# A change to a kernel

A Trainium2 kernel in Tile for eight cores. Each change is traced through the code before it is run; then its result is given, and at the end why.

## The inputs

From the reference program:

~~~python
D_MODEL = 1024
BATCH = 1
SEQ = 256
DEPTH = 2
N_HEADS = 16
HEAD_DIM = D_MODEL // N_HEADS
MOBA_BLOCK = 256
MOBA_TOPK = 3
Q_CHUNK = 32
ROPE_THETA = 10000.0
RWKV_HEAD = 64
RWKV_HEADS = D_MODEL // RWKV_HEAD
DECAY_LORA = 64
AAA_LORA = 64
GATE_LORA = 128
LNX_EPS = 64e-5
D_FF = ((8 * D_MODEL // 3 + 127) // 128) * 128
CONV_WIDTH = 3
N_MIXERS = 2
N_ATTN_LAYERS = (DEPTH + N_MIXERS - 1) // N_MIXERS
N_RWKV_LAYERS = DEPTH // N_MIXERS
RMS_EPS = 1e-6
kernel_name = 'moba_rwkv7_convffn_hybrid'
_first_inputs = setup_float32
_narrow_inputs = setup_float32
~~~

The reference program's inputs, by name, type and shape, before any split over the cores:

~~~text
x: bfloat16 [1, 256, 1024]
norm_mix: bfloat16 [2, 1024]
norm_ffn: bfloat16 [2, 1024]
norm_final: bfloat16 [1024]
attn_w_qkv: bfloat16 [1, 1024, 3072]
attn_w_o: bfloat16 [1, 1024, 1024]
rwkv_mu: bfloat16 [1, 6, 1024]
rwkv_w_rkv: bfloat16 [1, 3, 1024, 1024]
rwkv_w0: bfloat16 [1, 1024]
rwkv_w1: bfloat16 [1, 1024, 64]
rwkv_w2: bfloat16 [1, 64, 1024]
rwkv_a0: bfloat16 [1, 1024]
rwkv_a1: bfloat16 [1, 1024, 64]
rwkv_a2: bfloat16 [1, 64, 1024]
rwkv_g1: bfloat16 [1, 1024, 128]
rwkv_g2: bfloat16 [1, 128, 1024]
rwkv_k_k: bfloat16 [1, 1024]
rwkv_k_a: bfloat16 [1, 1024]
rwkv_r_k: bfloat16 [1, 16, 64]
rwkv_lnx_w: bfloat16 [1, 1024]
rwkv_lnx_b: bfloat16 [1, 1024]
rwkv_w_o: bfloat16 [1, 1024, 1024]
ffn_w_gate: bfloat16 [2, 1024, 2816]
ffn_w_up: bfloat16 [2, 1024, 2816]
ffn_conv_w: bfloat16 [2, 3, 2816]
ffn_conv_b: bfloat16 [2, 2816]
ffn_w_down: bfloat16 [2, 2816, 1024]
~~~

## The kernel

This version passes the check below. Parts that the changes do not touch are left out, as marked.

~~~python
import contextlib
import itertools
import math
import ml_dtypes
import numpy as np
import concourse.bass as bass
from concourse import mybir
BF = mybir.dt.bfloat16
F32 = mybir.dt.float32
HF = mybir.dt.float16
I32 = mybir.dt.int32
ALU = mybir.AluOpType
ACTF = mybir.ActivationFunctionType
AX = mybir.AxisListType
CORES = ("core_a", "core_b", "hbm")
S, D, FL = 256, 1024, 352
KT = 8
MT = ((0, 128), (128, 128), (256, 96))
HS = 64.0
XS = 16.0
KAPPA = math.exp(-0.5)
def input_shard_spec():
# ... lines 23 to 50 left out
    eye = np.eye(128, dtype=np.float32)
    i, j = p[:, None], p[None, :]
    causal = np.where(j > i, np.float32(-1e30), np.float32(0.0))
    same64 = (i // 64) == (j // 64)
# ... lines 55 to 68 left out
def kernel(tc, ins, outs):
    nc = tc.nc
    out = outs[0]
    V, A, G, T = nc.vector, nc.scalar, nc.gpsimd, nc.tensor
    cb_np, cnames, rope_np = _constants()
    with tc.sbuf_pool(name="w", bufs=1) as W, tc.psum_pool(name="ps", bufs=8) as PS:
        _body(tc, nc, ins, out, W, PS, V, A, G, T, cb_np, cnames, rope_np)
def _body(tc, nc, ins, out, W, PS, V, A, G, T, cb_np, cnames, rope_np):
    stack = contextlib.ExitStack()
    pools = [W]
    def phase(name):
        stack.close()
        pools[0] = stack.enter_context(tc.sbuf_pool(name=name, bufs=1, reuse_waits="tile"))
    def sb(name, shape, dt=BF, tag=None):
        return pools[0].tile(list(shape), dt, name=name, tag=tag or name)
    def wsb(name, shape, dt=BF, tag=None):
        return W.tile(list(shape), dt, name=name, tag=tag or name)
    def ps(name, dt=F32):
        return PS.tile([128, 512 if dt == F32 else 1024], dt, name=name, tag="ps")
    def mm(o, l, r, start=True, stop=True):
        return T.matmul(o, l, r, start=start, stop=stop)
    def act(o, i, f=ACTF.Copy, **k):
        return A.activation(o, i, f, **k)
    groups = [list(range(8))]
# ... lines 93 to 107 left out
    C = {n: cbt[:, k, :] for k, n in enumerate(cnames)}
    eye = eyeb[:]
# ... lines 110 to 117 left out
    def load_qkv(n):
        nc.sync.dma_start(
            out=wqkv[:, n, :, :],
            in_=ins["attn_w_qkv"][0, :, bass.ds(pid128 + n * D, 128)].rearrange("(j p) c -> p j c", p=128))
# ... lines 122 to 127 left out
    wo = [wsb("wo0", [128, KT, 128]), wsb("wo1", [128, KT, 128])]
# ... lines 129 to 135 left out
    def ld(out, in_, after=None):
        i = nc.sync.dma_start(out=out, in_=in_)
        if after is not None:
            tc.add_manual_dep(i.ins, after.ins.name,
                              mybir.DependencyInfo(mybir.DependencyClass.Sync, mybir.DependencyReason.DATA),
                              reason="pace the loads")
    def load_cb(after=None):
        ld(cbt[:], cb_d[:, 256:].rearrange("p (n c) -> p n c", c=128), after)
    def load_gu(l, after=None):
        ld(wg[l][:], ins["ffn_w_gate"][l, :, :].rearrange("(j p) c -> p j c", p=128), after)
        ld(wu[l][:], ins["ffn_w_up"][l, :, :].rearrange("(j p) c -> p j c", p=128), after)
    def load_down(l, after=None, ms=(0, 1, 2)):
        dv = ins["ffn_w_down"][l, :, :].rearrange("(r f) c -> f r c", r=8)
        for m in ms:
            o, w = MT[m]
            ld(wd[l][0:w, :, m, :], dv[o:o + w, :, :], after)
    def load_rkv(ns, after=None):
        for n in ns:
            c = (256, 128, 384)[n]
            ld(wall[:, :, c:c + 128], ins["rwkv_w_rkv"][0, n, :, :].rearrange("(j p) c -> p j c", p=128), after)
    def load_lora(after=None):
        for nme, c, n in (("rwkv_w1", 0, 64), ("rwkv_a1", 64, 64)):
            ld(wall[:, :, c:c + n], ins[nme][0, :, :].rearrange("(j p) c -> p j c", p=128), after)
    def load_g1(after=None):
        ld(wall[:, :, 512:640], ins["rwkv_g1"][0, :, :].rearrange("(j p) c -> p j c", p=128), after)
    def load_wo1(after=None):
        ld(wo[1][:], ins["rwkv_w_o"][0, :, :].rearrange("(j p) c -> p j c", p=128), after)
        ld(gfin[:], ins["norm_final"][bass.ds(pid128, 128)].partition_broadcast(128), after)
    vec = wsb("vec", [96, 128])
    vec2 = wsb("vec2", [8, FL])
# ... lines 166 to 168 left out
    NR = {}
    row = 0
    def vrow(name, ap, n):
        nonlocal row
        nc.gpsimd.dma_start(out=vec[row:row + n, :], in_=ap)
        NR[name] = row
        row += n
# ... lines 176 to 182 left out
    ld(xs[:], ins["x"][0, :, bass.ds(pid128, 128)].rearrange("(i p) c -> p i c", p=128))
    ld(wo[0][:], ins["attn_w_o"][0, :, :].rearrange("(j p) c -> p j c", p=128))
    ld(gv[0:1, :], ins["norm_ffn"][0:1, bass.ds(pid128, 128)])
    ld(gv[1:2, :], ins["norm_mix"][1:2, bass.ds(pid128, 128)])
    ld(gv[2:3, :], ins["norm_ffn"][1:2, bass.ds(pid128, 128)])
    load_lora()
    def load_mix(after):
        load_down(0, after, (1, 2))
        load_rkv((1,), after)
        load_cb(after)
        ld(l2[0:64, :], ins["rwkv_w2"][0, :, :], after)
        ld(l2[64:128, :], ins["rwkv_a2"][0, :, :], after)
        ld(g2[:], ins["rwkv_g2"][0, :, :], after)
        load_rkv((0,), after)
    e_attn = wsb("e_attn", [128, 2, 8, 128], HF)
    e_h = [wsb(f"e_h{k}", [128, 2, 8, 128], HF) for k in range(3)]
    e_ss = [wsb(f"e_ss{k}", [8, S]) for k in range(3)]
    e_act = [[wsb(f"e_act{l}_{m}", [128, 8, S], HF) for m in range(3)] for l in range(2)]
    e_z = wsb("e_z", [128, 2, 8, 128], HF)
    e_fin = wsb("e_fin", [128, 2, 8, 65], F32)
    shared = [e_attn, e_fin, e_z] + e_h + e_ss + e_act[0] + e_act[1]
    with tc.collective(replica_groups=groups, shared_outs=[t[:] for t in shared], sems=21) as cc:
        sems = list(cc.sems)
        stack2 = contextlib.ExitStack()
        stack2.enter_context(tc.manual_schedule(
            engines={mybir.EngineType.PE, mybir.EngineType.Activation, mybir.EngineType.DVE, mybir.EngineType.Pool}))
        def send(dst, src, pat):
            s = sems.pop(0)
            inc = cc.remote_dma_broadcast_einops(dst, src, remote_sem=s, repeat=pat)
            cc.wait_inc(s, inc, acquire=[dst])
        def ag(dst, src):
            send(dst, src, "R p f -> S p R f")
# ... lines 215 to 218 left out
        V.memset(cst[:, 3:4], math.log(HS))
        def rsqrt(o, i, eps, scale=1.0, post=None):
            act(o, i, ACTF.Ln, scale=scale, bias=cst[:, eps:eps + 1])
            if post is None:
                act(o, o, ACTF.Exp, scale=-0.5)
            else:
                act(o, o, ACTF.Exp, scale=-0.5, bias=post)
        A.preload_act_table_set("natural_log_exp_and_others")
        wcount = itertools.count()
        zt = wsb("zt", [128, S], HF)
        V.memset(zt[:], 0.0)
        def warm(n, w=S):
            p = ps(f"warm{next(wcount)}")
            return [mm(p[:, 0:w], zt[:, 0:128], zt[:, 0:w]) for _ in range(n)]
        warm(10)
        V.memset(zc[:, 0, :], 0.0)
        ones = wsb("ones", [8, 128])
        V.memset(ones[:], 1.0)
        onesd = wsb("onesd", [128, 1])
        V.memset(onesd[:], 1.0 / D)
        nmt = ps("nmt", BF)
        T.transpose(nmt[:, 0:8], nmr[:], eyeb[0:8, 0:8])
        nm0 = wsb("nm0", [128, 8], F32)
        V.tensor_scalar(out=nm0[:], in0=nmt[:, 0:8], scalar1=1.0 / XS, scalar2=None, op0=ALU.mult)
        V.tensor_copy(eyef[:], eyeb[:])
        V.tensor_copy(eyeh[:], eyeb[:])
        gsel = wsb("gsel", [128, 3], F32)
        vc = wsb("vc", [128, 96], F32)
        vc2 = wsb("vc2", [128, 24], F32)
        def columns():
            vt = ps("vt", BF)
            T.transpose(vt[:, 0:96], vec[:], eye[0:96, 0:96])
            V.tensor_copy(vc[:], vt[:, 0:96])
            vt2 = ps("vt2", BF)
            for m, (o, w) in enumerate(MT):
                T.transpose(vt2[0:w, 8 * m:8 * m + 8], vec2[:, o:o + w], eye[0:8, 0:8])
            V.tensor_copy(vc2[:, 0:16], vt2[:, 0:16])
            V.tensor_copy(vc2[0:96, 16:24], vt2[0:96, 16:24])
            pgv = ps("pgv", BF)
            T.transpose(pgv[:, 0:4], gv[:], eye[0:4, 0:4])
            V.tensor_scalar(out=gsel[:], in0=pgv[:, 0:3], scalar1=1.0 / HS, scalar2=None, op0=ALU.mult)
        def col(name, k=0, n=1, p=128):
            return vc[0:p, NR[name] + k:NR[name] + k + n]
# ... lines 262 to 269 left out
        def turn(i):
            for k in range(KT):
                T.transpose(x3[2 if i == 1 and k > 4 else i][:, k, :], x_sb[:, i, k * 128:(k + 1) * 128], eyeb[:])
        def xin(i, k, n):
            V.tensor_tensor(out=xT[:, k:k + n, i * 128:(i + 1) * 128], in0=x3[i][:, k:k + n, :],
                            in1=nm0[:, k:k + n].unsqueeze(2).to_broadcast([128, n, 128]), op=ALU.mult)
        def rotate(n):
            V.tensor_copy(wrot[:, n, :, :].rearrange("p k (h x f) -> p (k h) x f", h=2, x=2),
                          wqkv[:, n, :, :].rearrange("p k (h x f) -> p (k h) x f", h=2, x=2)[:, :, ::-1, :])
# ... lines 279 to 299 left out
        def qmm(p, w, i):
            for k in range(KT):
                mm(p[:, 128 * i:128 * i + 128], w[:, k, :], xT[:, k, 128 * i:128 * i + 128],
                   i == 0 and k == 0, i == 1 and k == KT - 1)
        def roped(n):
            sc_ = 0.125 if n == 0 else 1.0
            V.scalar_tensor_tensor(out=rt1[:, n, :], in0=pq[n][:, 0:S], scalar=sc_, in1=rpr[:, 0, :], op0=ALU.mult, op1=ALU.mult)
            V.scalar_tensor_tensor(out=rt2[:, n, :], in0=prt[n][:, 0:S], scalar=sc_, in1=rpr[:, 1, :], op0=ALU.mult, op1=ALU.mult)
            V.tensor_tensor(out=qr[:, n, :], in0=rt1[:, n, :], in1=rt2[:, n, :], op=ALU.add)
# ... lines 309 to 342 left out
        def rowmax(n):
            w = 128 * (n // 2 + 1)
            V.tensor_reduce(out=nmx[:, n:n + 1], in_=sc[n][:, 0:w], axis=AX.X, op=ALU.max, negate=True)
            pr[n] = sb(f"pr{n}", [128, w], HF)
            act(pr[n][:], sc[n][:, 0:w], ACTF.Exp, bias=nmx[:, n:n + 1], accum_out=sm[:, n:n + 1])
        def diag(n, eng=V):
            V.reciprocal(rsm[:, n:n + 1], sm[:, n:n + 1])
            dgn[n] = sb(f"dgn{n}", [128, 128], HF)
            eng.tensor_scalar(out=dgn[n][:], in0=eyeh[:], scalar1=rsm[:, n:n + 1], scalar2=1.0, op0=ALU.mult, op1=ALU.mult)
        pt = [ps("pt0"), ps("pt10"), ps("pt11")]
        pT = [sb("pT0", [128, 2, 128], HF), sb("pT1", [128, 2, 2, 128], HF)]
# ... lines 354 to 360 left out
        rowmax(3)
        warm(8)
        for h in range(2):
            mm(pt[0][:, 128 * h:128 * h + 128], pr[h][:], dgn[h][:])
        V.tensor_copy(pT[0][:], pt[0][:, 0:S].rearrange("p (h t) -> p h t", h=2))
        diag(2)
        warm(3)
        for h in range(2):
            hp = slice(64 * h, 64 * h + 64)
            mm(po[0][hp, 0:128], vv[:, 0, hp], pT[0][:, h, :])
        act(aT[:, 0, :], po[0][:, 0:128])
        ag(e_attn[:, 0], aT[:, 0, :])
        diag(3)
        for h in range(2):
# ... lines 375 to 377 left out
            if h == 0:
                act(pT[1][:, h], src)
                warm(1)
            else:
                V.tensor_copy(pT[1][:, h], src)
                load_down(0, j, (0,))
                warm(2)
        for h in range(2):
            hp = slice(64 * h, 64 * h + 64)
            mm(po[1][hp, 0:128], vv[:, 0, hp], pT[1][:, h, 0, :], True, False)
            mm(po[1][hp, 0:128], vv[:, 1, hp], pT[1][:, h, 1, :], False, True)
        V.tensor_copy(aT[:, 1, :], po[1][:, 0:128])
        ag(e_attn[:, 1], aT[:, 1, :])
        columns()
        hf = [wsb(f"hf{k}", [128, S], F32) for k in range(3)]
        def emit_h(k, ph, gcol, halves=None):
            hb = wsb(f"hb{k}", [128, 2, 128], HF, tag="hb")
            sq = wsb(f"sq{k}", [128, 2, 128], tag="sq")
            for i in range(2):
                if halves is not None:
                    halves(i)
                act(hb[:, i, :], ph[i][:, 0:128], ACTF.Copy, scale=gcol)
                ag(e_h[k][:, i], hb[:, i, :])
                act(sq[:, i, :], ph[i][:, 0:128], ACTF.Square)
                V.tensor_copy(hf[k][:, 128 * i:128 * i + 128], ph[i][:, 0:128])
            warm(4)
            pss = ps(f"pss{k}")
            mm(pss[0:1, 0:S], onesd[:], sq[:].rearrange("p i t -> p (i t)"))
            ssb = wsb(f"ssb{k}", [1, S], tag="ssb")
            V.tensor_copy(ssb[:], pss[0:1, 0:S])
            send(e_ss[k][:], ssb[:], "R p f -> S (R p) f")
        def rstd(k):
            prs = ps(f"prs{k}")
            mm(prs[:, 0:S], ones[:], e_ss[k][:])
            r = wsb(f"rstd{k}", [128, S], F32)
            rsqrt(r[:], prs[:, 0:S], 0, post=cst[:, 3:4])
            return r
        dgs = {}
        def conv_taps(l):
            dgs[l] = wsb(f"dgs{l}", [128, 3, 3, 128])
            for m, (o, w) in enumerate(MT):
                for c in range(3):
                    V.tensor_scalar(out=dgs[l][0:w, m, c, 0:w], in0=eye[0:w, 0:w],
                                    scalar1=vc2[0:w, 8 * m + 3 * l + c:8 * m + 3 * l + c + 1], scalar2=None, op0=ALU.mult)
        def ffn(l, resid, down, hook=None):
            eh, hk = e_h[2 * l], 2 * l
            pg, pu, sl, gs = {}, {}, {}, {}
            r = None
            def part(p, wt, m, i):
                o, w = MT[m]
                for k in range(KT):
                    j = mm(p[0:w, 128 * i:128 * i + 128], wt[:, k, o:o + w], eh[:, i, k, :],
                           i == 0 and k == 0, i == 1 and k == KT - 1)
                return j
            def whole(p, wt, m):
                o, w = MT[m]
                for k in range(KT):
                    mm(p[0:w, 0:S].rearrange("p (i t) -> p i t", i=2), wt[:, k, o:o + w], eh[:, :, k, :], k == 0, k == KT - 1)
            def gate_out(m):
                o, w = MT[m]
                gs[m] = wsb(f"gs{l}{m}", [128, S + 2], HF, tag=f"gs{m}")
                V.memset(gs[m][:, 0:2], 0.0)
                V.tensor_tensor(out=gs[m][0:w, 2:S + 2], in0=pg[m][0:w, 0:S], in1=r[0:w, :], op=ALU.mult)
            def conv(m):
                o, w = MT[m]
                pc = ps(f"pc{l}{m}")
                for c in range(3):
                    mm(pc[0:w, 0:S], dgs[l][0:w, m, c, 0:w], gs[m][0:w, c:c + S], c == 0, c == 2)
                s0 = wsb(f"s0{l}{m}", [128, S], HF if m == 0 else F32, tag=f"s0{m}")
                act(s0[0:w, :], pc[0:w, 0:S], ACTF.Silu, bias=vc2[0:w, 8 * m + 6 + l:8 * m + 7 + l])
                if m == 0:
                    sl[m] = s0
                else:
                    sl[m] = wsb(f"sl{l}{m}", [128, S], F32, tag=f"sl{m}")
                    V.tensor_tensor(out=sl[m][0:w, :], in0=s0[0:w, :], in1=r[0:w, :], op=ALU.mult)
            def fin(m, src):
                o, w = MT[m]
                ab = wsb(f"ab{l}{m}", [128, S], HF, tag=f"ab{m}")
                V.tensor_tensor(out=ab[0:w, :], in0=src[0:w, 0:S], in1=sl[m][0:w, :], op=ALU.mult)
                ag(e_act[l][m][0:w, :, :], ab[0:w, :])
# ... lines 458 to 462 left out
            part(pg[0], wg[l], 0, 1)
            A.preload_act_table_set("silu_and_others")
            part(pu[0], wu[l], 0, 1)
            gate_out(0)
# ... lines 467 to 481 left out
            whole(pu[2], wu[l], 2)
            A.preload_act_table_set("natural_log_exp_and_others")
            fin(2, pu[2])
            resid()
            for m in range(2):
                for c in range(8):
                    for i in range(2):
                        j = down(m, c, MT[m][1], i)
                    if m == 0 and c == 0 and hook is not None:
                        hook(j)
        wA = wall
        wB = wsb("wB", [128, KT, 640])
        BLK = {"k": (128, 128, 2), "w": (0, 64, 1), "a": (64, 64, 4), "r": (256, 128, 0), "g": (512, 128, 5), "v": (384, 128, 3)}
        def prep_mul(eng, b, k):
            c, n, mu = BLK[b]
            o, i, sc_ = wB[:, k, c:c + n], wall[:, k, c:c + n], col("mu", 8 * mu + k)
            if eng is A:
                act(o, i, ACTF.Copy, scale=sc_)
            elif eng is G:
                G.tensor_scalar(out=o, in0=i, scalar1=sc_, scalar2=1.0, op0=ALU.mult, op1=ALU.mult)
            else:
                V.tensor_scalar(out=o, in0=i, scalar1=sc_, scalar2=None, op0=ALU.mult)
        def prep_sub(b, eng=V):
            c, n, mu = BLK[b]
            eng.tensor_tensor(out=wA[:, :, c:c + n], in0=wall[:, :, c:c + n], in1=wB[:, :, c:c + n], op=ALU.subtract)
        def prep_block(b):
            for k in range(KT):
                prep_mul(V, b, k)
            prep_sub(b)
        hv = wsb("hv", [128, 4], F32)
        V.tensor_scalar(out=hv[:, 0:1], in0=col("rwkv_w0"), scalar1=0.5, scalar2=None, op0=ALU.mult)
        V.tensor_scalar(out=hv[:, 1:2], in0=col("rwkv_a0"), scalar1=0.5, scalar2=None, op0=ALU.mult)
        V.tensor_scalar(out=hv[:, 2:3], in0=col("rwkv_k_a"), scalar1=0.5, scalar2=None, op0=ALU.mult)
        V.tensor_scalar(out=hv[:, 3:4], in0=col("rwkv_k_a"), scalar1=-0.5, scalar2=1.0, op0=ALU.mult, op1=ALU.add)
        lnb2 = wsb("lnb2", [128, S], F32)
        G.tensor_copy(lnb2[:], col("rwkv_lnx_b").to_broadcast([128, S]))
        conv_taps(0)
        ph = [ps("ph00"), ps("ph01")]
        for i in range(2):
            mm(ph[i][:, 0:128], xs[:, i, :], eye, True, False)
        warm(8)
        def wo_part(l, ph, e):
            def run(i):
                for r in range(8):
                    j = mm(ph[i][:, 0:128], wo[l][:, r, :], e[:, i, r, :], False, r == 7)
                if l == 0 and i == 1:
                    load_mix(j)
            return run
        emit_h(0, ph, gsel[:, 0:1], wo_part(0, ph, e_attn))
        conv_taps(1)
        prep_block("w")
        prep_block("a")
        ph1 = [ps("ph10"), ps("ph11")]
        def resid0():
            for i in range(2):
                mm(ph1[i][:, 0:128], eyef[:], hf[0][:, 128 * i:128 * i + 128], True, False)
        def down0(m, c, w, i):
            return mm(ph1[i][:, 0:128], wd[0][0:w, c, m, :], e_act[0][m][0:w, c, 128 * i:128 * i + 128],
                      False, m == 2 and c == 7)
        def last0(i):
            for c in range(8):
                down0(2, c, MT[2][1], i)
        ffn(0, resid0, down0, load_g1)
        for k in range(KT):
            prep_mul(A, "r", k)
        prep_block("k")
        emit_h(1, ph1, gsel[:, 1:2], last0)
        j = warm(9)[4]
        load_rkv((2,), j)
        load_wo1(j)
        load_gu(1, j)
        load_down(1, j)
        phase("rwkv")
        HP = (slice(0, 64), slice(64, 128))
        NC4 = range(4)
        def ch(ap):
            return ap.rearrange("p (c t) -> p c t", c=4)
        def bc4(m):
            return m.unsqueeze(1).to_broadcast([128, 4, 64])
        cs = sb("cs", [128, S + 1], F32)
        V.memset(cs[:, 0:1], 0.0)
        xn = sb("xn", [128, KT, S + 1], HF)
        V.memset(xn[:, :, 0:1], 0.0)
        prep_sub("r")
        for k in range(KT):
            prep_mul(A, "g", k)
        e1 = e_h[1]
        pk = ps("pk")
        def halves(p):
            return p.rearrange("p (i t) -> p i t", i=2)
        def raw_k(i):
            for k in range(KT):
                for a, w in ((0, wB), (256, wA)):
                    mm(pk[:, a + 128 * i:a + 128 * i + 128], w[:, k, 128:256], e1[:, i, k, :],
                       i == 0 and k == 0 and a == 0, i == 1 and k == KT - 1 and a == 256)
        def raw_l(p, k):
            mm(halves(p[:, 0:S]), wB[:, k, 0:128], e1[:, :, k, :], k == 0, False)
            mm(halves(p[:, S:2 * S]), wA[:, k, 0:128], e1[:, :, k, :], False, k == KT - 1)
        mixk, mixl = sb("mixk", [128, 2 * S + 1], HF), sb("mixl", [128, 2 * S + 1], HF)
        V.memset(mixk[:, 0:1], 0.0)
        V.memset(mixl[:, 0:1], 0.0)
        def mixed(dst, t, p):
            V.tensor_tensor(out=t[:, 1:2 * S + 1].rearrange("p (a t) -> p a t", a=2), in0=p[:, :].rearrange("p (a t) -> p a t", a=2),
                            in1=r1[:].unsqueeze(1).to_broadcast([128, 2, S]), op=ALU.mult)
            V.tensor_tensor(out=dst[:], in0=t[:, 0:S], in1=t[:, S + 1:2 * S + 1], op=ALU.add)
        def pmm(p, c, k):
            mm(p, wA[:, k, c:c + 128], xn[:, k, 1:S + 1], k == 0, False)
            return mm(p, wB[:, k, c:c + 128], xn[:, k, 0:S], False, k == KT - 1)
        def proj(name, c, between={}):
            p = ps(name)[:, 0:S]
            for k in range(KT):
                if k in between:
                    between[k]()
                pmm(p, c, k)
            return p
        raw_k(0)
        r1 = rstd(1)
        raw_k(1)
        prep_sub("g")
        kr = sb("kr", [128, S], HF)
        mixed(kr, mixk, pk)
        ksq = sb("ksq", [128, S])
        act(ksq[:], kr[:], ACTF.Square, scale=col("rwkv_k_k"))
        for k in range(KT):
            eng = G if k % 3 == 2 else V
            eng.tensor_tensor(out=halves(xn[:, k, 1:S + 1]), in0=e1[:, :, k, :], in1=halves(r1[:]), op=ALU.mult)
            if k == 1:
                pn = ps("pn")
                yy = sb("yy", [128, 4], F32)
                pl = ps("pl")
                for q in range(KT):
                    if q == 6:
                        for i in range(2):
                            mm(pn[:, 2 * i:2 * i + 2], ksq[:, 128 * i:128 * i + 128], C["same64"][:, 0:128:64])
                    raw_l(pl, q)
                V.tensor_scalar(out=yy[:], in0=pn[:, 0:4], scalar1=1e-24, scalar2=None, op0=ALU.max)
                act(yy[:], yy[:], ACTF.Ln)
                act(yy[:], yy[:], ACTF.Exp, scale=-0.5)
        A.preload_act_table_set("exp_and_others")
        rnb = sb("rnb", [128, 4, 64], F32)
        G.tensor_copy(rnb[:], yy[:].unsqueeze(2).to_broadcast([128, 4, 64]))
        lsum, lo = sb("lsum", [128, S], HF), sb("lo", [64, S], HF)
        mixed(lsum, mixl, pl)
        act(lo[:], lsum[0:64, :], ACTF.Tanh)
        for k in range(3):
            prep_mul(A, "v", k)
        pwa = ps("pwa")
        pal = ps("pal")
        prn = ps("prn")
        def loras():
            mm(pwa[:, 0:S], l2[0:64, :], lo[:])
            mm(pal[:, 0:S], l2[64:128, :], lsum[64:128, :])
        def rnorm():
            for i in range(2):
                mm(prn[:, 128 * i:128 * i + 128], rnb[:, 2 * i:2 * i + 2, :].rearrange("p h k -> p (h k)"), eyef[:])
        pr_ = proj("pr", 256, {4: rnorm, 6: loras})
        kk = sb("kk", [128, S], F32)
        V.scalar_tensor_tensor(out=kk[:], in0=kr[:], scalar=col("rwkv_k_k"), in1=prn[:, 0:S], op0=ALU.mult, op1=ALU.mult)
        th = sb("th", [128, 2, S], F32)
        act(th[:, 0, :], pwa[:, 0:S], ACTF.Tanh, scale=0.5, bias=hv[:, 0:1])
        act(th[:, 1, :], pal[:, 0:S], ACTF.Tanh, scale=0.5, bias=hv[:, 1:2])
        for k in range(3, KT):
            prep_mul(V if k % 2 else A, "v", k)
        prep_sub("v", G)
        V.tensor_tensor_scan(out=cs[:, 1:S + 1], data0=onesf[:], data1=th[:, 0, :], initial=0.0, op0=ALU.add, op1=ALU.add)
        csm = sb("csm", [128, 4, 65], F32)
        mid = cs[:, 32:S:64].unsqueeze(2)
        V.tensor_tensor(out=csm[:, :, 0:64], in0=ch(cs[:, 0:S]), in1=mid.to_broadcast([128, 4, 64]), op=ALU.subtract)
        V.tensor_tensor(out=csm[:, :, 64:65], in0=cs[:, 64:S + 1:64].unsqueeze(2), in1=mid, op=ALU.subtract)
        dc = sb("dc", [128, 3], F32)
        V.tensor_tensor(out=dc[:], in0=cs[:, 96:S:64], in1=cs[:, 32:192:64], op=ALU.subtract)
        ee = sb("ee", [128, 4, 65], F32)
        ei = sb("ei", [128, 4, 64], F32)
        act(ei[:], csm[:, :, 1:65], ACTF.Exp, scale=0.5 * KAPPA)
        act(ee[:], csm[:], ACTF.Exp, scale=-0.5 * KAPPA)
        fst = sb("fst", [128, 3], F32)
        act(fst[:], dc[:], ACTF.Exp, scale=-0.5 * KAPPA)
        kf = sb("kf", [128, S], F32)
        G.tensor_scalar(out=kf[:], in0=th[:, 1, :], scalar1=hv[:, 2:3], scalar2=hv[:, 3:4], op0=ALU.mult, op1=ALU.add)
        pv = proj("pv_", 384)
        bb = sb("bb", [128, S], F32)
        V.scalar_tensor_tensor(out=bb[:], in0=th[:, 1, :], scalar=1.0, in1=kk[:], op0=ALU.add, op1=ALU.mult)
        bt = sb("bt", [128, 4, 64])
        V.scalar_tensor_tensor(out=bt[:], in0=ch(bb[:]), scalar=0.5, in1=ei[:], op0=ALU.mult, op1=ALU.mult)
        AR = sb("AR", [128, 4, 2, 64])
        V.scalar_tensor_tensor(out=AR[:, :, 0, :], in0=ch(kk[:]), scalar=-1.0, in1=ee[:, :, 0:64], op0=ALU.mult, op1=ALU.mult)
        k2 = sb("k2", [128, S], F32)
        G.tensor_tensor(out=k2[:], in0=kr[:], in1=kf[:], op=ALU.mult)
        kt = sb("kt", [128, 4, 64])
        G.tensor_tensor(out=kt[:], in0=ch(k2[:]), in1=ei[:], op=ALU.mult)
        V.tensor_tensor(out=AR[:, :, 1, :], in0=ch(pr_), in1=ee[:, :, 1:65], op=ALU.mult)
        vT = sb("vT", [128, S], HF)
        act(vT[:], pv)
        def bmm(o, L, R, start=True, stop=True, cs_=NC4):
            for c in cs_:
                for h in HP:
                    mm(o(h, c), L[h, c, :], R[h, c, :], start is True or (start == 0 and c == cs_[0]),
                       stop is True or (stop == 0 and c == cs_[-1]))
        def bank(name):
            p = ps(name)
            return p, (lambda h, c: p[h, 64 * c:64 * c + 64])
        def pk4(name, dt=HF):
            return sb(name, [128, 4, 64], dt)
        def wide(p):
            return p[:, :].rearrange("p (c a t) -> p c a t", c=4, a=2)
        def flat(a):
            return a.rearrange("p c t -> p (c t)")
        def step(name, dst, L, R, eng, add=None):
            p, f = bank(name)
            if add is not None:
                mm(p[:, 0:S], eye, flat(add[:]), True, False)
            bmm(f, L, R, True if add is None else None, True if add is None else 0)
            if eng == "A":
                act(flat(dst[:]), p[:, 0:S])
            else:
                V.tensor_copy(flat(dst[:]), p[:, 0:S])
        gA, fA = bank("gA")
        bmm(fA, AR[:, :, 0, :], bt)
        gAT, fAT = bank("gAT")
        bmm(fAT, bt, AR[:, :, 0, :])
        pgl = ps("pgl")[:, 0:S]
        def gproj(*ks):
            for k in ks:
                pmm(pgl, 512, k)
        AT, A0, AO, RB, E1 = pk4("AT"), pk4("A0"), pk4("AO"), pk4("RB"), pk4("E1")
        MK = sb("MK", [128, 4, 2, 64], HF)
        A2, A2t, A4, A4t, A8 = pk4("A2"), pk4("A2t"), pk4("A4"), pk4("A4t"), pk4("A8")
        E2, E4, DD, NN, NT, N2T = pk4("E2"), pk4("E4"), pk4("DD"), pk4("NN"), pk4("NT"), pk4("N2T")
        Z0, Z1, Z2, Z3 = pk4("Z0"), pk4("Z1"), pk4("Z2"), pk4("Z3")
        W1, W2, W3 = pk4("W1", BF), pk4("W2", BF), pk4("W3", BF)
        Vc = pk4("Vc")
        gproj(0, 1)
        V.tensor_tensor(out=A0[:], in0=ch(gA[:, 0:S]), in1=bc4(C["l16"][:, 0:64]), op=ALU.mult)
        V.tensor_tensor(out=AT[:], in0=ch(gAT[:, 0:S]), in1=bc4(C["u16"][:, 0:64]), op=ALU.mult)
        G.tensor_tensor(out=E1[:], in0=AT[:], in1=bc4(C["eye64"][:, 0:64]), op=ALU.add)
        ptr = ps("ptr", BF)
        for n, src in enumerate((AR[:, :, 0, :], bt)):
            for c in range(4 if n == 0 else 3):
                for h in HP:
                    q = (0, 4)[n] + c
                    T.transpose(ptr[h, 64 * q:64 * q + 64], src[h, c, :], eye[h, h])
        step("pA2", A2, AT, A0, "V")
        step("pA2t", A2t, A0, AT, "A")
        for c in range(3):
            for h in HP:
                T.transpose(ptr[h, 64 * (7 + c):64 * (7 + c) + 64], kt[h, c, :], eye[h, h])
        gK, _ = bank("gK")
        for c in NC4:
            for h in HP:
                mm(gK[h, 128 * c:128 * c + 128], kt[h, c, :], AR[h, c, :, :].rearrange("p a t -> p (a t)"))
        V.tensor_tensor(out=AO[:], in0=ch(gA[:, 0:S]), in1=bc4(C["lo16"][:, 0:64]), op=ALU.mult)
        gproj(2)
        pvt, fvt = bank("pvt")
        for c in NC4:
            for h in HP:
                mm(fvt(h, c), vT[h, 64 * c:64 * c + 64], C["cen"][h, 0:64])
        step("pA4", A4, A2t, A2, "V")
        step("pA4t", A4t, A2, A2t, "A")
        step("pE2", E2, A2, E1, "A", add=E1)
        V.tensor_tensor(out=MK[:, :, 0, :], in0=wide(gK)[:, :, 0, :], in1=bc4(C2["mk"][:, 0, :]), op=ALU.mult)
        gproj(3, 4)
        step("pA8", A8, A4t, A4, "A")
        gproj(5)
        step("pE4", E4, A4, E2, "V", add=E2)
        tok = sb("tok", [128, 10, 64])
        act(Vc[:], ch(pvt[:, 0:S]))
        gR, fR = bank("gR")
        bmm(fR, bt, AR[:, :, 1, :])
        Bk, Kk = tok[:, 4:7, :], tok[:, 7:10, :]
        gproj(6, 7)
        bp = sb("bp", [128, S], HF)
        V.scalar_tensor_tensor(out=bp[:], in0=pr_, scalar=col("rwkv_r_k"), in1=k2[:], op0=ALU.mult, op1=ALU.mult)
        step("pDD", DD, A8, E4, "V", add=E4)
        act(tok[:].rearrange("p a b -> p (a b)"), ptr[:, 0:640])
        step("pZ0", Z0, MK[:, :, 0, :], Vc, "A")
        gl = sb("gl", [128, S], F32)
        glb = sb("glb", [128, S], HF)
        V.tensor_tensor(out=MK[:, :, 1, :], in0=wide(gK)[:, :, 1, :], in1=bc4(C2["mk"][:, 1, :]), op=ALU.mult)
        step("pNT", NT, AO, DD, "V")
        step("pNN", NN, DD, AO, "A")
        step("pW1", W1, DD, tok[:, 0:4, :], "A")
        step("pZ1", Z1, DD, Z0, "V")
        act(gl[:], pgl, ACTF.Tanh, scale=0.5)
        G.tensor_scalar(out=glb[:], in0=gl[:], scalar1=0.5, scalar2=0.5, op0=ALU.mult, op1=ALU.add)
        pbo = ps("pbo")
        mm(pbo[:, 0:S], C["same64"], bp[:])
        warm(2)
        step("pN2T", N2T, NN, NT, "V")
        step("pW2", W2, NT, W1, "A", add=W1)
        A.preload_act_table_set("natural_log_exp_and_others")
        step("pZ2", Z2, NT, Z1, "V", add=Z1)
        V.tensor_tensor(out=RB[:], in0=ch(gR[:, 0:S]), in1=bc4(C["uin"][:, 0:64]), op=ALU.mult)
        warm(1)
        step("pW3", W3, N2T, W2, "V", add=W2)
        pS = [ps(f"pS{c}") for c in range(3)]
        for c in range(3):
            for h in HP:
                mm(pS[c][h, 0:64], Kk[h, c, :], Vc[h, c, :], True, False)
        step("pZ3", Z3, N2T, Z2, "A", add=Z2)
        bon = sb("bon", [128, S], F32)
        V.tensor_tensor(out=bon[:], in0=pbo[:, 0:S], in1=vT[:], op=ALU.mult)
        G.tensor_tensor(out=bon[:], in0=bon[:], in1=lnb2[:], op=ALU.add)
        pgt = ps("pgt")
        gt = sb("gt", [128, S], F32)
        bg = sb("bg", [128, S], F32)
        pph = ps("pph")
        mm(pph[:, 0:128], eye, C2["eye64r"], True, False)
        for c in (1, 2):
            for h in HP:
                mm(pph[h, 64 * c - 64:64 * c], W3[h, c, :], Bk[h, c, :], False, c == 2)
        Ph = sb("Ph", [128, 2, 64])
        act(flat(Ph[:]), pph[:, 0:128])
        S1 = [pk4(f"S{c}", BF)[:, 0, :] for c in range(1, 4)]
        for c in range(3):
            for h in HP:
                mm(pS[c][h, 0:64], Bk[h, c, :], Z3[h, c, :], False, c == 0)
            if c == 0:
                V.tensor_scalar(out=S1[0], in0=pS[0][:, 0:64], scalar1=fst[:, 0:1], scalar2=None, op0=ALU.mult)
        pQ, fQ = bank("pQ")
        mm(ch(pQ[:, 0:S]), eye, AR[:, :, 1, :], True, False)
        bmm(fQ, W3, RB, None, 0, cs_=(1, 2, 3))
        Q = pk4("Q", BF)
        act(Q[:, 1:4, :], ch(pQ[:, 0:S])[:, 1:4, :])
        mm(pgt[:, 0:S], g2[:], glb[:])
        z = sb("z", [128, 2, 128], HF)
        pya = [ps("py0"), ps("py1")]
        def fy(h, c):
            return pya[c // 2][h, 64 * (c % 2):64 * (c % 2) + 64]
        for i in range(2):
            cc2 = (2 * i, 2 * i + 1)
            bmm(fy, Vc, MK[:, :, 1, :], 0, None, cs_=cc2)
            bmm(fy, Z3, RB, None, None, cs_=cc2)
        def state(c):
            for h in HP:
                mm(pS[c][h, 0:64], Ph[h, c - 1, :], S1[c - 1][h, :], False, True)
            V.tensor_scalar(out=S1[c], in0=pS[c][:, 0:64], scalar1=fst[:, c:c + 1], scalar2=None, op0=ALU.mult)
        def readout(c):
            for h in HP:
                mm(fy(h, c), S1[c - 1][h, :], Q[h, c, :], False, c % 2 == 1)
        ysq, rv, yw = sb("ysq", [128, 2, 128]), sb("rv", [128, 2, 128], F32), sb("yw", [128, 2, 128], F32)
        pva = [ps("pva0"), ps("pva1")]
        def norm_sq(i):
            act(ysq[:, i, :], pya[i][:, 0:128], ACTF.Square)
            mm(pva[i][:, 0:128], C["same64"], ysq[:, i, :])
        def norm_in(i):
            V.scalar_tensor_tensor(out=yw[:, i, :], in0=pya[i][:, 0:128], scalar=col("rwkv_lnx_w"),
                                   in1=gt[:, 128 * i:128 * i + 128], op0=ALU.mult, op1=ALU.mult)
        def norm_out(i):
            rsqrt(rv[:, i, :], pva[i][:, 0:128], 1, scale=1.0 / 64)
            V.tensor_tensor(out=yw[:, i, :], in0=yw[:, i, :], in1=rv[:, i, :], op=ALU.mult)
            V.tensor_tensor(out=z[:, i, :], in0=yw[:, i, :], in1=bg[:, 128 * i:128 * i + 128], op=ALU.add)
            ag(e_z[:, i], z[:, i, :])
        state(1)
        readout(1)
        act(gt[:], pgt[:, 0:S])
        G.tensor_tensor(out=bg[:], in0=bon[:], in1=gt[:], op=ALU.mult)
        warm(2)
        state(2)
        readout(2)
        norm_sq(0)
        readout(3)
        norm_in(0)
        norm_out(0)
        norm_sq(1)
        norm_in(1)
        norm_out(1)
        ph2 = [ps("ph20"), ps("ph21")]
        for i in range(2):
            mm(ph2[i][:, 0:128], eyef[:], hf[1][:, 128 * i:128 * i + 128], True, False)
        warm(4)
        emit_h(2, ph2, gsel[:, 2:3], wo_part(1, ph2, e_z))
        pf = [ps("pf0"), ps("pf1")]
        def resid1():
            for i in range(2):
                mm(pf[i][:, 0:128], hf[2][:, i * 128:(i + 1) * 128], eyef[:], True, False)
        def down1(m, c, w, i):
            mm(pf[i][:, 0:128], e_act[1][m][0:w, c, i * 128:(i + 1) * 128], wd[1][0:w, c, m, :], False, m == 2 and c == 7)
        ffn(1, resid1, down1)
        fb = wsb("fb", [128, 2, 65], F32)
        fj = wsb("fj", [128, 128])
        for i in range(2):
            for c in range(8):
                down1(2, c, MT[2][1], i)
            V.tensor_tensor(out=fb[:, i, 0:64].bitcast(BF), in0=pf[i][:, 0:128], in1=gfin[:], op=ALU.mult)
            act(fj[:], pf[i][:, 0:128], ACTF.Square, accum_out=fb[:, i, 64:65])
            send(e_fin[:, i], fb[:, i, :], "R p f -> S p R f")
        fss = wsb("fss", [128, 2], F32)
        ob = wsb("ob", [128, 2, D])
        for i in range(2):
            V.tensor_reduce(out=fss[:, i:i + 1], in_=e_fin[:, i, :, 64:65], axis=AX.XY, op=ALU.add)
            rsqrt(fss[:, i:i + 1], fss[:, i:i + 1], 0, scale=1.0 / D)
            V.tensor_scalar(out=ob[:, i, :].rearrange("p (r f) -> p r f", r=8), in0=e_fin[:, i, :, 0:64].bitcast(BF),
                            scalar1=fss[:, i:i + 1], scalar2=None, op0=ALU.mult)
# ... lines 875 to 878 left out
~~~

## The check

Each version is built for the chip and then run in the instruction-level simulator with its race detector on. The run must end, and the outputs must be finite and agree with the reference within bounds. A version can fail by a data race, a semaphore race, a deadlock, NaN or inf, wrong values, a read of memory that it has not written, or a refusal by the build. The simulator fills memory that was never written with NaN and refuses most reads of bytes that still belong to an earlier tile. Tile gives a tile its slot at its first write; tiles of one tag take their slots in the order in which the code first writes them, while other ready work may be reordered; a deadlock over slots is found when the kernel is built. The race detector takes semaphore waits and drains, with what follows from them, as order. Queue order serves between TensorE's matmuls and transposes, except in the row-tile case below; on another engine it does not order a compute instruction's write after an earlier compute instruction's read, whatever the distance. It also counts as data races, when nothing orders them, two engines on one PSUM bank and 32-partition quadrant, reads included; two matmuls from different row tiles of one tiling mode into one bank and quadrant; and two Pool instructions in which different Q7 cores both read or both write the same 16 partitions, the cores being counted from each operand's start partition. A wait on an engine's compute instruction covers its earlier compute instructions. Most reads of SBUF or PSUM bytes last written under another tensor's name are refused, padding included.

## Change 1, to the kernel above

~~~diff
--- before.py
+++ after.py
@@ -194,6 +194,7 @@
         ld(l2[64:128, :], ins["rwkv_a2"][0, :, :], after)
         ld(g2[:], ins["rwkv_g2"][0, :, :], after)
         load_rkv((0,), after)
+        load_g1(after)
     e_attn = wsb("e_attn", [128, 2, 8, 128], HF)
     e_h = [wsb(f"e_h{k}", [128, 2, 8, 128], HF) for k in range(3)]
     e_ss = [wsb(f"e_ss{k}", [8, S]) for k in range(3)]
@@ -402,10 +403,11 @@
                 V.tensor_copy(hf[k][:, 128 * i:128 * i + 128], ph[i][:, 0:128])
             warm(4)
             pss = ps(f"pss{k}")
-            mm(pss[0:1, 0:S], onesd[:], sq[:].rearrange("p i t -> p (i t)"))
+            j = mm(pss[0:1, 0:S], onesd[:], sq[:].rearrange("p i t -> p (i t)"))
             ssb = wsb(f"ssb{k}", [1, S], tag="ssb")
             V.tensor_copy(ssb[:], pss[0:1, 0:S])
             send(e_ss[k][:], ssb[:], "R p f -> S (R p) f")
+            return j
         def rstd(k):
             prs = ps(f"prs{k}")
             mm(prs[:, 0:S], ones[:], e_ss[k][:])
@@ -413,12 +415,13 @@
             rsqrt(r[:], prs[:, 0:S], 0, post=cst[:, 3:4])
             return r
         dgs = {}
-        def conv_taps(l):
+        def conv_taps(l, eng=V):
             dgs[l] = wsb(f"dgs{l}", [128, 3, 3, 128])
             for m, (o, w) in enumerate(MT):
                 for c in range(3):
-                    V.tensor_scalar(out=dgs[l][0:w, m, c, 0:w], in0=eye[0:w, 0:w],
-                                    scalar1=vc2[0:w, 8 * m + 3 * l + c:8 * m + 3 * l + c + 1], scalar2=None, op0=ALU.mult)
+                    eng.tensor_scalar(out=dgs[l][0:w, m, c, 0:w], in0=eye[0:w, 0:w],
+                                      scalar1=vc2[0:w, 8 * m + 3 * l + c:8 * m + 3 * l + c + 1], scalar2=1.0,
+                                      op0=ALU.mult, op1=ALU.mult)
         def ffn(l, resid, down, hook=None):
             eh, hk = e_h[2 * l], 2 * l
             pg, pu, sl, gs = {}, {}, {}, {}
@@ -523,13 +526,11 @@
         def wo_part(l, ph, e):
             def run(i):
                 for r in range(8):
-                    j = mm(ph[i][:, 0:128], wo[l][:, r, :], e[:, i, r, :], False, r == 7)
-                if l == 0 and i == 1:
-                    load_mix(j)
+                    mm(ph[i][:, 0:128], wo[l][:, r, :], e[:, i, r, :], False, r == 7)
             return run
-        emit_h(0, ph, gsel[:, 0:1], wo_part(0, ph, e_attn))
-        conv_taps(1)
-        prep_block("w")
+        load_mix(emit_h(0, ph, gsel[:, 0:1], wo_part(0, ph, e_attn)))
+        for k in range(KT):
+            prep_mul(G, "w", k)
         prep_block("a")
         ph1 = [ps("ph10"), ps("ph11")]
         def resid0():
@@ -541,13 +542,14 @@
         def last0(i):
             for c in range(8):
                 down0(2, c, MT[2][1], i)
-        ffn(0, resid0, down0, load_g1)
+        ffn(0, resid0, down0, lambda j: load_rkv((2,), j))
         for k in range(KT):
             prep_mul(A, "r", k)
+        prep_sub("w")
         prep_block("k")
-        emit_h(1, ph1, gsel[:, 1:2], last0)
-        j = warm(9)[4]
-        load_rkv((2,), j)
+        for k in range(KT):
+            prep_mul(V, "g", k)
+        j = emit_h(1, ph1, gsel[:, 1:2], last0)
         load_wo1(j)
         load_gu(1, j)
         load_down(1, j)
@@ -563,8 +565,9 @@
         xn = sb("xn", [128, KT, S + 1], HF)
         V.memset(xn[:, :, 0:1], 0.0)
         prep_sub("r")
+        prep_sub("g")
         for k in range(KT):
-            prep_mul(A, "g", k)
+            prep_mul(G if k % 4 == 3 else A, "v", k)
         e1 = e_h[1]
         pk = ps("pk")
         def halves(p):
@@ -597,34 +600,35 @@
         raw_k(0)
         r1 = rstd(1)
         raw_k(1)
-        prep_sub("g")
+        prep_sub("v")
         kr = sb("kr", [128, S], HF)
         mixed(kr, mixk, pk)
         ksq = sb("ksq", [128, S])
         act(ksq[:], kr[:], ACTF.Square, scale=col("rwkv_k_k"))
+        def xnorm(eng, *ks):
+            for k in ks:
+                eng.tensor_tensor(out=halves(xn[:, k, 1:S + 1]), in0=e1[:, :, k, :], in1=halves(r1[:]), op=ALU.mult)
+        xnorm(G, 2, 5, 7)
+        xnorm(V, 0, 1)
+        pn = ps("pn")
+        yy = sb("yy", [128, 4], F32)
+        pl = ps("pl")
         for k in range(KT):
-            eng = G if k % 3 == 2 else V
-            eng.tensor_tensor(out=halves(xn[:, k, 1:S + 1]), in0=e1[:, :, k, :], in1=halves(r1[:]), op=ALU.mult)
-            if k == 1:
-                pn = ps("pn")
-                yy = sb("yy", [128, 4], F32)
-                pl = ps("pl")
-                for q in range(KT):
-                    if q == 6:
-                        for i in range(2):
-                            mm(pn[:, 2 * i:2 * i + 2], ksq[:, 128 * i:128 * i + 128], C["same64"][:, 0:128:64])
-                    raw_l(pl, q)
-                V.tensor_scalar(out=yy[:], in0=pn[:, 0:4], scalar1=1e-24, scalar2=None, op0=ALU.max)
-                act(yy[:], yy[:], ACTF.Ln)
-                act(yy[:], yy[:], ACTF.Exp, scale=-0.5)
+            if k == 6:
+                for i in range(2):
+                    mm(pn[:, 2 * i:2 * i + 2], ksq[:, 128 * i:128 * i + 128], C["same64"][:, 0:128:64])
+            raw_l(pl, k)
+        V.tensor_scalar(out=yy[:], in0=pn[:, 0:4], scalar1=1e-24, scalar2=None, op0=ALU.max)
+        act(yy[:], yy[:], ACTF.Ln)
+        act(yy[:], yy[:], ACTF.Exp, scale=-0.5)
+        xnorm(V, 3)
         A.preload_act_table_set("exp_and_others")
         rnb = sb("rnb", [128, 4, 64], F32)
         G.tensor_copy(rnb[:], yy[:].unsqueeze(2).to_broadcast([128, 4, 64]))
         lsum, lo = sb("lsum", [128, S], HF), sb("lo", [64, S], HF)
         mixed(lsum, mixl, pl)
         act(lo[:], lsum[0:64, :], ACTF.Tanh)
-        for k in range(3):
-            prep_mul(A, "v", k)
+        xnorm(V, 4, 6)
         pwa = ps("pwa")
         pal = ps("pal")
         prn = ps("prn")
@@ -640,9 +644,6 @@
         th = sb("th", [128, 2, S], F32)
         act(th[:, 0, :], pwa[:, 0:S], ACTF.Tanh, scale=0.5, bias=hv[:, 0:1])
         act(th[:, 1, :], pal[:, 0:S], ACTF.Tanh, scale=0.5, bias=hv[:, 1:2])
-        for k in range(3, KT):
-            prep_mul(V if k % 2 else A, "v", k)
-        prep_sub("v", G)
         V.tensor_tensor_scan(out=cs[:, 1:S + 1], data0=onesf[:], data1=th[:, 0, :], initial=0.0, op0=ALU.add, op1=ALU.add)
         csm = sb("csm", [128, 4, 65], F32)
         mid = cs[:, 32:S:64].unsqueeze(2)
@@ -714,6 +715,7 @@
         V.tensor_tensor(out=A0[:], in0=ch(gA[:, 0:S]), in1=bc4(C["l16"][:, 0:64]), op=ALU.mult)
         V.tensor_tensor(out=AT[:], in0=ch(gAT[:, 0:S]), in1=bc4(C["u16"][:, 0:64]), op=ALU.mult)
         G.tensor_tensor(out=E1[:], in0=AT[:], in1=bc4(C["eye64"][:, 0:64]), op=ALU.add)
+        conv_taps(1, G)
         ptr = ps("ptr", BF)
         for n, src in enumerate((AR[:, :, 0, :], bt)):
             for c in range(4 if n == 0 else 3):
@@ -730,7 +732,6 @@
             for h in HP:
                 mm(gK[h, 128 * c:128 * c + 128], kt[h, c, :], AR[h, c, :, :].rearrange("p a t -> p (a t)"))
         V.tensor_tensor(out=AO[:], in0=ch(gA[:, 0:S]), in1=bc4(C["lo16"][:, 0:64]), op=ALU.mult)
-        gproj(2)
         pvt, fvt = bank("pvt")
         for c in NC4:
             for h in HP:
@@ -739,21 +740,20 @@
         step("pA4t", A4t, A2, A2t, "A")
         step("pE2", E2, A2, E1, "A", add=E1)
         V.tensor_tensor(out=MK[:, :, 0, :], in0=wide(gK)[:, :, 0, :], in1=bc4(C2["mk"][:, 0, :]), op=ALU.mult)
-        gproj(3, 4)
         step("pA8", A8, A4t, A4, "A")
-        gproj(5)
         step("pE4", E4, A4, E2, "V", add=E2)
         tok = sb("tok", [128, 10, 64])
         act(Vc[:], ch(pvt[:, 0:S]))
-        gR, fR = bank("gR")
-        bmm(fR, bt, AR[:, :, 1, :])
         Bk, Kk = tok[:, 4:7, :], tok[:, 7:10, :]
-        gproj(6, 7)
+        gproj(2, 3)
         bp = sb("bp", [128, S], HF)
         V.scalar_tensor_tensor(out=bp[:], in0=pr_, scalar=col("rwkv_r_k"), in1=k2[:], op0=ALU.mult, op1=ALU.mult)
         step("pDD", DD, A8, E4, "V", add=E4)
         act(tok[:].rearrange("p a b -> p (a b)"), ptr[:, 0:640])
         step("pZ0", Z0, MK[:, :, 0, :], Vc, "A")
+        gR, fR = bank("gR")
+        bmm(fR, bt, AR[:, :, 1, :])
+        gproj(4)
         gl = sb("gl", [128, S], F32)
         glb = sb("glb", [128, S], HF)
         V.tensor_tensor(out=MK[:, :, 1, :], in0=wide(gK)[:, :, 1, :], in1=bc4(C2["mk"][:, 1, :]), op=ALU.mult)
@@ -761,23 +761,23 @@
         step("pNN", NN, DD, AO, "A")
         step("pW1", W1, DD, tok[:, 0:4, :], "A")
         step("pZ1", Z1, DD, Z0, "V")
+        gproj(5, 6)
+        pbo = ps("pbo")
+        mm(pbo[:, 0:S], C["same64"], bp[:])
+        step("pN2T", N2T, NN, NT, "V")
+        gproj(7)
+        step("pW2", W2, NT, W1, "A", add=W1)
         act(gl[:], pgl, ACTF.Tanh, scale=0.5)
         G.tensor_scalar(out=glb[:], in0=gl[:], scalar1=0.5, scalar2=0.5, op0=ALU.mult, op1=ALU.add)
-        pbo = ps("pbo")
-        mm(pbo[:, 0:S], C["same64"], bp[:])
-        warm(2)
-        step("pN2T", N2T, NN, NT, "V")
-        step("pW2", W2, NT, W1, "A", add=W1)
-        A.preload_act_table_set("natural_log_exp_and_others")
         step("pZ2", Z2, NT, Z1, "V", add=Z1)
         V.tensor_tensor(out=RB[:], in0=ch(gR[:, 0:S]), in1=bc4(C["uin"][:, 0:64]), op=ALU.mult)
         warm(1)
-        step("pW3", W3, N2T, W2, "V", add=W2)
+        step("pW3", W3, N2T, W2, "A", add=W2)
         pS = [ps(f"pS{c}") for c in range(3)]
         for c in range(3):
             for h in HP:
                 mm(pS[c][h, 0:64], Kk[h, c, :], Vc[h, c, :], True, False)
-        step("pZ3", Z3, N2T, Z2, "A", add=Z2)
+        step("pZ3", Z3, N2T, Z2, "V", add=Z2)
         bon = sb("bon", [128, S], F32)
         V.tensor_tensor(out=bon[:], in0=pbo[:, 0:S], in1=vT[:], op=ALU.mult)
         G.tensor_tensor(out=bon[:], in0=bon[:], in1=lnb2[:], op=ALU.add)
@@ -791,6 +791,7 @@
                 mm(pph[h, 64 * c - 64:64 * c], W3[h, c, :], Bk[h, c, :], False, c == 2)
         Ph = sb("Ph", [128, 2, 64])
         act(flat(Ph[:]), pph[:, 0:128])
+        A.preload_act_table_set("natural_log_exp_and_others")
         S1 = [pk4(f"S{c}", BF)[:, 0, :] for c in range(1, 4)]
         for c in range(3):
             for h in HP:
@@ -801,7 +802,7 @@
         mm(ch(pQ[:, 0:S]), eye, AR[:, :, 1, :], True, False)
         bmm(fQ, W3, RB, None, 0, cs_=(1, 2, 3))
         Q = pk4("Q", BF)
-        act(Q[:, 1:4, :], ch(pQ[:, 0:S])[:, 1:4, :])
+        V.tensor_copy(Q[:, 1:4, :], ch(pQ[:, 0:S])[:, 1:4, :])
         mm(pgt[:, 0:S], g2[:], glb[:])
         z = sb("z", [128, 2, 128], HF)
         pya = [ps("py0"), ps("py1")]
@@ -833,12 +834,12 @@
             ag(e_z[:, i], z[:, i, :])
         state(1)
         readout(1)
-        act(gt[:], pgt[:, 0:S])
-        G.tensor_tensor(out=bg[:], in0=bon[:], in1=gt[:], op=ALU.mult)
         warm(2)
         state(2)
         readout(2)
         norm_sq(0)
+        act(gt[:], pgt[:, 0:S])
+        G.tensor_tensor(out=bg[:], in0=bon[:], in1=gt[:], op=ALU.mult)
         readout(3)
         norm_in(0)
         norm_out(0)
~~~

### Trace

1. The diff, hunk by hunk, without judgement.
 - `load_mix` gains `load_g1(after)`: a DMA into `wall[:, :, 512:640]`.
 - `emit_h` returns `j`, the `pss` matmul.
 - `conv_taps` takes `eng` and adds `scalar2=1.0`, `op1=ALU.mult`.
 - `wo_part` no longer calls `load_mix`; the call now follows `emit_h(0, ...)`. `conv_taps(1)` leaves this place. Block "w" becomes eight `prep_mul(G, "w", k)`.
 - The `ffn(0)` hook is now `load_rkv((2,), j)`. `prep_sub("w")` and eight V multiplies for "g" are added; `warm(9)` goes, and the later loads pace on `emit_h(1)`.
 - After `phase("rwkv")`: `prep_sub("g")` moves up, then "v" multiplies run on G for k = 3, 7 and on A otherwise.
 - `prep_sub("v")` moves to V after `raw_k(1)`. The `xn` loop becomes `xnorm` calls, and the `pl`/`pn` loop is flattened. The old "v" preparation is removed.
 - `conv_taps(1, G)` enters after `E1`.
 - `gproj` calls and `gR` move; `gl`/`glb` follow `pW2`; W3 goes to A and Z3 to V.
 - The natural-log preload moves after `Ph`; `Q` is copied by V; `gt` and `bg` follow `norm_sq(0)`.

2. Loads into `wall`. Does every block land before its first reader? `load_lora()` writes columns 0:64 and 64:128 early, so "w" and "a" have sources. `load_mix` writes 128:256 (k), 256:384 (r) and now 512:640 (g) before, in code order, `prep_mul(A, "r", k)`, `prep_block("k")` and `prep_mul(V, "g", k)`. Column base `(256, 128, 384)[2]` is 384, so the hook writes 384:512 before the "v" multiplies. Tile derives waits from those accesses. All five blocks plus v total 640 columns, the width of `wB`.

3. Could the pacing form a cycle? `load_mix` now depends on the `pss` matmul. That matmul needs `sq`, from `ph` after `wo_part(0, ph, e_attn)`. Behind it stand `wo[0]`, `e_attn` and `xs` data, none loaded by `load_mix`. The `ffn` hook still passes `j` from `down0`, which returns its matmul; at m = 0, c = 0 it reads `wd[0][0:w, 0, 0, :]`, loaded by the earlier `load_down(0, j, (0,))`. `emit_h(1)` needs wd parts 1 and 2, already issued by `load_mix`, and nothing from `load_wo1` or `load_gu(1)`. Every edge points backwards. Part of `ffn` is left out; its visible use of the hook decides this.

4. Block "w". G writes `wB[:, k, 0:64]` for k = 0, 3, 7, then `prep_sub("w")` on V writes `wall[:, :, 0:64]` in place as wall minus wB. Is anything between reading the unsubtracted half as `wA`? `prep_block("a")` touches 64:128 only, "r" touches 256:384, and `raw_l` comes after `prep_sub("w")`. The in-place operand has the same address pattern for output and in0, so no shifted overlap arises.

5. Pool legality. `G.tensor_scalar` receives SBUF `wall`, an fp32 column of `vc`, and immediate 1.0; `conv_taps(1, G)` receives `eye`, `vc2` and SBUF `dgs1`. The Trainium skill (GPSIMD reference) forbids Pool only PSUM here, and none is used. Do different Q7 cores touch the same partitions? All operands start at partition 0, over 128, 128 and 96 partitions, so core k stays on 16k to 16k+15. For m = 2, `vc2[0:96, 16:24]` was written in `columns()`; column 8·2+3·1+2 = 21 lies inside. `dgs[1]` is set well before `ffn(1)`. No uninitialised row is read.

6. `xn` coverage: G does 2, 5, 7; V does 0, 1, then 3, then 4, 6. That is all eight, each before `proj("pr", ...)`. `r1` comes from `rstd(1)` earlier. `prep_mul` for "v": k = 0 A, k = 3 G, k = 7 G; `prep_sub("v")` precedes `proj("pv_", 384)`. The "g" subtraction precedes `gproj(0, 1)`.

7. Accumulation of `pgl`. Order is 0, 1; 2, 3; 4; 5, 6; 7. Start falls on k = 0 and stop on k = 7, each once. `act(gl[:], pgl, ...)` stands after `gproj(7)`, and `glb` before `mm(pgt[:, 0:S], g2[:], glb[:])`. No other group shares the bank, because each live tile has its own slot.

8. PSUM slots, eight of tag "ps". Can a first write need a slot whose release lies later? At `pvt`: pr, pgl, ptr, gK, pvt after AO frees gA, so five; with pA4, pA4t and pE2 eight, and those three release through their own copies. At `pDD`: bp has released pr and Vc has released pvt. At `gR`: the tok copy has released ptr, leaving pgl, gK, gR. At `pbo`: pgl, gR, pbo, as MK's second half released gK. At `pS`: pgl and gR are released by gl and RB, giving pbo, pS0 to pS2 plus pW3; `pZ3`, then bon frees pbo. At `py1`, even before releases: pS0, pS1, pS2, pph, pQ, pgt, py0, py1 make eight, and pS0, pph and pQ have earlier readers that release them. Holding `pgt` longer adds it at `warm(2)`: pS2, pgt, py0, py1, warm, possibly pS1. At `pva0`: pgt, py0, py1, pva0. No slot wait points forwards.

9. Activation tables. The yy Ln and Exp still precede the `exp_and_others` preload. gl's Tanh, th and ei use that set; gl now runs after W2's Copy but still before the natural-log preload. Thereafter come Copy and Square, then `norm_out`'s Ln and Exp. The Trainium skill (ScalarE LUT page) says the named natural-log set has both exp and ln and that a missing function gives silent garbage; no Tanh falls after the moved preload until `silu_and_others` is loaded anew.

10. Bank conflicts and tail. `norm_sq(0)` has A read `pya[0]`, later V reads it in `norm_in(0)`; `readout(3)` writes `pya[1]`. A reads `pgt` after PE finishes it. The Trainium skill (PSUM page) makes same bank and quadrant by two engines an error, but Tile orders such pairs in one tensor. Row tiles: `gR` keeps output half equal to operand half, so the two tiles stay in different quadrants. `gt` is written before `norm_in(0)`, and `bg` before `norm_out(0)`.

11. Engine swaps. Q on V, W3 on A and Z3 on V read fp32 PSUM and write SBUF with the same shapes. Collective sends remain 2 + 9 + 6 + 2 + 2 = 21, matching `sems=21`. No tile is added, so space does not grow.

12. Weighing. No fault was established. The riskiest new access is `prep_mul(G, "w", k)` with its subtraction put off past `ffn(0)`, closed by `prep_sub("w")` standing before `raw_l`; next is the longer-held `pgt`, closed by the slot count of step 8. The forecast is a pass, with residual doubt over the lines left out.

Verdict before the run: it passes the check (chance of passing: 86 in 100).

### Result

The version passed the check.

## Why change 1 passed

A near version read memory that it had not written, or went out of bounds:

~~~text
concourse.bass_interp.WorkerFailure: Worker process crashed during simulation: 1 (exit code 1), 2 (exit code 1), 3 (exit code 1), 4 (exit code 1), 5 (exit code 1), 6 (exit code 1), 7 (exit code 1), 8 (exit code 1)
Worker 1 raised RuntimeError: Attempt to read data for sbuf tensor xn_804 (id: 108) accessed memory that's potentially conflicting with
- wqkv_116 (line 83, id: 13)
(The other workers' errors are in this exception's `raised`, and on stderr.)
~~~

From that version to this one:

~~~diff
--- before.py
+++ after.py
@@ -416,10 +416,11 @@
             return r
         dgs = {}
-        def conv_taps(l):
+        def conv_taps(l, eng=V):
             dgs[l] = wsb(f"dgs{l}", [128, 3, 3, 128])
             for m, (o, w) in enumerate(MT):
                 for c in range(3):
-                    V.tensor_scalar(out=dgs[l][0:w, m, c, 0:w], in0=eye[0:w, 0:w],
-                                    scalar1=vc2[0:w, 8 * m + 3 * l + c:8 * m + 3 * l + c + 1], scalar2=None, op0=ALU.mult)
+                    eng.tensor_scalar(out=dgs[l][0:w, m, c, 0:w], in0=eye[0:w, 0:w],
+                                      scalar1=vc2[0:w, 8 * m + 3 * l + c:8 * m + 3 * l + c + 1], scalar2=1.0,
+                                      op0=ALU.mult, op1=ALU.mult)
         def ffn(l, resid, down, hook=None):
             eh, hk = e_h[2 * l], 2 * l
@@ -529,6 +530,6 @@
             return run
         load_mix(emit_h(0, ph, gsel[:, 0:1], wo_part(0, ph, e_attn)))
-        conv_taps(1)
-        prep_block("w")
+        for k in range(KT):
+            prep_mul(G, "w", k)
         prep_block("a")
         ph1 = [ps("ph10"), ps("ph11")]
@@ -545,4 +546,5 @@
         for k in range(KT):
             prep_mul(A, "r", k)
+        prep_sub("w")
         prep_block("k")
         for k in range(KT):
@@ -627,5 +629,5 @@
         mixed(lsum, mixl, pl)
         act(lo[:], lsum[0:64, :], ACTF.Tanh)
-        xnorm(V, 4)
+        xnorm(V, 4, 6)
         pwa = ps("pwa")
         pal = ps("pal")
@@ -640,5 +642,4 @@
         kk = sb("kk", [128, S], F32)
         V.scalar_tensor_tensor(out=kk[:], in0=kr[:], scalar=col("rwkv_k_k"), in1=prn[:, 0:S], op0=ALU.mult, op1=ALU.mult)
-        xnorm(V, 6)
         th = sb("th", [128, 2, S], F32)
         act(th[:, 0, :], pwa[:, 0:S], ACTF.Tanh, scale=0.5, bias=hv[:, 0:1])
@@ -715,4 +716,5 @@
         V.tensor_tensor(out=AT[:], in0=ch(gAT[:, 0:S]), in1=bc4(C["u16"][:, 0:64]), op=ALU.mult)
         G.tensor_tensor(out=E1[:], in0=AT[:], in1=bc4(C["eye64"][:, 0:64]), op=ALU.add)
+        conv_taps(1, G)
         ptr = ps("ptr", BF)
         for n, src in enumerate((AR[:, :, 0, :], bt)):
~~~

The place most easily broken is the split `xn` normalisation. `proj("pr", 256, ...)` runs `pmm` for every k, reading `xn[:, k, 1:S + 1]` and `xn[:, k, 0:S]`. All eight k must therefore be written earlier in code order. Here they are: `xnorm(G, 2, 5, 7)`, `xnorm(V, 0, 1)`, `xnorm(V, 3)` and `xnorm(V, 4, 6)` all precede `proj("pr", ...)`.

The near version had `xnorm(V, 4)` there and `xnorm(V, 6)` only after `kk`, which follows that projection. Its message says a read of `xn_804` met bytes still belonging to `wqkv_116`. The message names neither the reading instruction nor k. The printed lines settle it: `proj("pr", ...)` reads all eight slices, k = 6 is the only one whose normalisation the near version put after that projection, and no other difference alters who writes `xn` or when.

The deciding rule has two sources. Tile derives waits from the access history in code order, so a read placed before its write gets no wait for it. By the check and the message, most reads of bytes last written under another tensor's name are refused, the read of `xn_804` among them. In the kernel before change 1, the `for k in range(KT)` loop wrote all eight slices before the projection. On a chip, stale `wqkv` bytes would enter `pr`; not run.

The trace in hindsight. Step 6 decided it: it counted 2, 5, 7; 0, 1; 3; 4, 6 and placed all eight slices before `proj("pr", ...)`, which is exactly what the near version lacked. One step holds a false statement: step 4 says that G writes `wB[:, k, 0:64]` for k = 0, 3, 7, but the loop `for k in range(KT): prep_mul(G, "w", k)` writes all eight k, as step 1 says; k = 3 and 7 are the slices G takes of block "v". Its conclusion stands, since `prep_sub("w")` reads `wB` after all eight writes and comes before `raw_l`. Recounted: the sends are 2 + 9 + 6 + 2 + 2 = 21, the `pgl` order covers 0 to 7 once, column 8·2 + 3 + 2 is 21, and the `py1` list has eight entries. Step 12 named `prep_mul(G, "w", k)` as riskiest; the near run points to `xnorm(V, 4, 6)` instead. Step 3 could not see the left-out part of `ffn` and rested on the visible use of the hook. The pass settles, for the simulator, the doubts over slots, pacing and Pool operands; it proves nothing about a chip.

To carry over. When a loop that fills a tile slice by slice is split into several calls spread between other work, list the slices each call writes and check that all of them stand, in code order, before the first consumer that loops over every slice.
